# A change to a kernel

A Trainium2 kernel in raw Bass. Each change is traced through the code before it is run; then its result is given, and at the end why.

## The inputs

From the reference program:

~~~python
D_MODEL = 1024
BATCH = 1
SEQ = 512
DEPTH = 1
DEC_BATCH = 8
DEC_SEQ = 8
PAST_LEN = 4096
PAGE_SIZE = 128
D_MIX = D_MODEL
D_CONV = D_MIX // 2
D_POOL = D_MIX - D_CONV
CONV_HEADS = 8
CONV_WIDTH = 31
POOL_WINDOWS = (2, 4, 8, 16)
POOL_GROUPS = len(POOL_WINDOWS)
POOL_GROUP_DIM = D_POOL // POOL_GROUPS
POOL_MAX = max(POOL_WINDOWS)
D_FF = 2816
N_MOD = 9
HALF = 0.5
EPS = 1e-6
kernel_name = "hybrid_conformer_conv_multiscale_pool_decoder_step"
_drawn_inputs = setup_inputs
def setup_inputs(seed: int = 0) -> dict:
    key = jax.random.key(seed)
    ks = jax.random.split(key, 26)
    def nrm(k, shape, scale=1.0):
        return jax.random.normal(k, shape, jnp.float32) * scale
    def gain(k, shape):
        return 1.0 + nrm(k, shape, 0.05)
    return {
        "x_prompt": nrm(ks[0], (BATCH, SEQ, D_MODEL)),
        "x_sample": nrm(ks[1], (DEC_BATCH, DEC_SEQ, D_MODEL)),
        "state_conv": nrm(ks[2], (DEPTH, DEC_BATCH, CONV_WIDTH - 1, D_CONV), 0.5),
        "state_pool": nrm(ks[3], (DEPTH, DEC_BATCH, POOL_MAX - 1, D_POOL)),
        "c_prompt": nrm(ks[4], (BATCH, D_MODEL)),
        "c_sample": nrm(ks[5], (DEC_BATCH, D_MODEL)),
        "w_ada": nrm(ks[6], (DEPTH, D_MODEL, N_MOD * D_MODEL), 0.02),
        "b_ada": nrm(ks[7], (DEPTH, N_MOD * D_MODEL), 0.01),
        "g_ffn1": gain(ks[8], (DEPTH, D_MODEL)),
        "w_ffn1_up": nrm(ks[9], (DEPTH, D_MODEL, 2 * D_FF), D_MODEL ** -0.5),
        "w_ffn1_down": nrm(ks[10], (DEPTH, D_FF, D_MODEL), D_FF ** -0.5),
        "g_mix": gain(ks[11], (DEPTH, D_MODEL)),
        "w_in": nrm(ks[12], (DEPTH, D_MODEL, 2 * D_CONV + D_POOL), D_MODEL ** -0.5),
        "w_dw": nrm(ks[13], (DEPTH, CONV_WIDTH, D_CONV), CONV_WIDTH ** -0.5),
        "b_dw": nrm(ks[14], (DEPTH, D_CONV), 0.01),
        "ln_g": gain(ks[15], (DEPTH, D_CONV)),
        "ln_b": nrm(ks[16], (DEPTH, D_CONV), 0.01),
        "w_pool": nrm(ks[17], (DEPTH, POOL_GROUPS, POOL_GROUP_DIM, POOL_GROUP_DIM), POOL_GROUP_DIM ** -0.5),
        "pool_scale": gain(ks[18], (DEPTH, D_POOL)),
        "w_out": nrm(ks[19], (DEPTH, D_MIX, D_MODEL), D_MIX ** -0.5),
        "g_ffn2": gain(ks[20], (DEPTH, D_MODEL)),
        "w_ffn2_up": nrm(ks[21], (DEPTH, D_MODEL, 2 * D_FF), D_MODEL ** -0.5),
        "w_ffn2_down": nrm(ks[22], (DEPTH, D_FF, D_MODEL), D_FF ** -0.5),
        "g_final": gain(ks[23], (D_MODEL,)),
    }
def setup_inputs(seed=0):
    import zlib
    import numpy as np
    out = dict(_drawn_inputs(seed))
    spreads = {}
    factors = {'b_ada': 3.86,
     'g_ffn1': 5.841,
     'b_dw': 8.0,
     'ln_g': 27.686,
     'ln_b': 200.0,
     'pool_scale': 21.685,
     'g_ffn2': 6.014}
    for name, (base, spread) in spreads.items():
        noise = np.random.default_rng([zlib.crc32(name.encode()), seed]).standard_normal(out[name].shape)
        drawn = base * np.exp(spread * noise) if base else spread * noise
        out[name] = __import__('jax').numpy.asarray(drawn.astype(out[name].dtype))
    for name, factor in factors.items():
        out[name] = (out[name] * factor).astype(out[name].dtype)
    return out
~~~

## The kernel

This version passes the check below. Parts that the changes do not touch are left out, as marked.

~~~python
from contextlib import ExitStack
import concourse.bass as bass
from concourse import mybir
F32 = mybir.dt.float32
F32R = mybir.dt.float32r
ALU = mybir.AluOpType
ACT = mybir.ActivationFunctionType
P = 128
D_MODEL = 1024
SEQ = 512
DEC_BATCH = 8
DEC_SEQ = 8
# ... lines 13 to 22 left out
GROUPS = len(WINDOWS)
# ... lines 24 to 31 left out
FFN_UNITS = sum(FF_PARTS) + len(FF_PARTS) * KD // 2
FFN1 = 0
MIX = FFN1 + FFN_UNITS
GLU = tuple(MIX + n for n in (0, 2, 4, 5))
POOL_IN = tuple(MIX + n for n in (1, 3))
OUT = MIX + len(GLU) + len(POOL_IN)
# ... lines 38 to 88 left out
def plain(u):
    return u - sum(f < u for f in FAST)
# ... lines 91 to 116 left out
def trunk(nc, x_in, w_units, w_ada, w_pool, vectors, conv_state, pool_state,
          y_out, conv_p_out, pool_p_out, conv_s_out, pool_s_out):
    ctx = ExitStack()
    with ctx:
# ... lines 121 to 124 left out
        with nc.sbuf_tensor("h_hi", [P, KH, H_SLOT], F32R) as h_hi, \
                nc.sbuf_tensor("h_lo", [P, KH, H_SLOT], F32R) as h_lo:
            pass
        with nc.sbuf_tensor("ada_hi", [P, KH, H_SLOT], F32) as ada_hi, \
                nc.sbuf_tensor("ada_lo", [P, KH, H_SLOT], F32) as ada_lo:
            pass
        with ExitStack() as under:
# ... lines 132 to 137 left out
            wp_hi = alias("wp_hi", [P, GROUPS * P], F32R)
# ... lines 139 to 150 left out
        with nc.sbuf_tensor("x_hi_plain", [P, X_T1, KH, HALF], F32), \
                nc.sbuf_tensor("conv_s", [P, CONV_CHUNKS, CONV_S], F32) as conv_s, \
                nc.sbuf_tensor("pool_s", [P, GROUPS, POOL_S], F32) as pool_s, \
                nc.sbuf_tensor("sums_c", [P, POOL_P + POOL_S], F32) as sums_c, \
                nc.sbuf_tensor("last_taps", [P, TOKENS], F32) as last_taps:
            pass
        x_hi = sb("x_hi", [P, 7, KH, HALF], F32R)
        with nc.sbuf_tensor("x_lo_plain", [P, X_T1, KH, HALF], F32), \
                nc.sbuf_tensor("pooled_hi", [P, 2, TOKENS], F32R) as pooled_hi, \
                nc.sbuf_tensor("pooled_lo", [P, 2, TOKENS], F32R) as pooled_lo, \
                nc.sbuf_tensor("diag", [P, DIAGONALS, P], F32) as diag, \
                nc.sbuf_tensor("wp_raw", [P, GROUPS * P], F32) as wp_raw:
# ... lines 163 to 221 left out
        vec_in, state_in, wp_in = sem("vec_in"), sem("state_in"), sem("wp_in")
# ... lines 223 to 228 left out
        ada_used, ada_copied, ada_turned = sem("ada_used"), sem("ada_copied"), sem("ada_turned")
# ... lines 230 to 245 left out
        tile_done = (sem("tile_a_done"), sem("tile_b_done"))
# ... lines 247 to 263 left out
        wp_hi_ready, wp_lo_ready = sem("wp_hi_ready"), sem("wp_lo_ready")
# ... lines 265 to 338 left out
        def _(sp):
# ... lines 340 to 362 left out
            load_pairs(2, MIX // 2)
# ... lines 364 to 366 left out
            sp.dma_start(wp_raw[:], w_pool).then_inc(wp_in, 16)
            load_pairs(MIX // 2, OUT // 2 + 1)
            sp.wait_ge(tile_read[0], plain(OUT))
            sp.wait_ge(tile_read[1], plain(OUT))
# ... lines 371 to 390 left out
        def _(pe):
            def ada_products(s, first=0, last=ADA_QUARTERS):
                pe.wait_ge(cond_ready, 1)
                if first == 0:
# ... lines 395 to 397 left out
                    elif s in (3, 4):
                        pe.wait_ge(c11_gate, ups_before(MIX))
# ... lines 400 to 429 left out
            def unit_tile(u, t, kc, block, parts, hidden=None):
                pe.wait_ge(tile_read[t], plain(u))
# ... lines 432 to 435 left out
                mm.then_inc(tile_done[t], 1)
            def last_tile(u, kc, block, parts, n):
                pe.wait_ge(tile_read[1], plain(u))
                hi, lo = parts
                for h in range(2):
# ... lines 441 to 447 left out
                    mm.then_inc((tile_half_done, tile_done[1])[h], 1)
# ... lines 449 to 475 left out
            def unit_chunk(u, k):
                for t in range(2):
                    mm = passes(tiles[t], u % 2, up_block(t, k), x_parts, k, k == 0, k == KD - 1)
                    if k == KD - 1:
                        mm.then_inc(tile_done[t], 1)
            def unit_by_chunk(u, arrive, after=None):
                pe.wait_ge(w_lo_ready, u + 1)
                for t in range(2):
                    pe.wait_ge(tile_read[t], plain(u))
# ... lines 485 to 508 left out
            def banks_free(u):
                pe.wait_ge(tile_read[FAST[u] % 2], plain(u))
# ... lines 511 to 579 left out
            def fillers(n, count):
                pe.wait_ge(tile_read[0], plain((MIX, FFN2)[n - 1]))
# ... lines 582 to 618 left out
            def pool_product(g):
# ... lines 620 to 623 left out
                for n, (w, r) in enumerate(((wp_hi, pooled_hi), (wp_hi, pooled_lo), (wp_lo, pooled_hi))):
# ... lines 625 to 676 left out
            unit_by_chunk(MIX, lambda k: lo_at(1, k), last_products)
            ada_turn(5)
            for u in range(MIX + 1, OUT - 1):
# ... lines 680 to 683 left out
            def conv_batch(b):
                if b == 0:
                    pe.wait_ge(tile_read[1], plain(OUT))
                    pe.wait_ge(tile_read[0], plain(OUT))
# ... lines 688 to 750 left out
        def _(act):
# ... lines 752 to 759 left out
            def ada_load_first(s):
                for q in range(ADA_SLOTS):
                    ada_load(ADA_QUARTERS * s + q)
            def ada_copy(s):
                act.wait_ge(ada_used, ADA_QUARTERS * (s + 1))
                act.wait_ge(ada_turned, copies(s) - 1)
                nc.scalar.activation(ada_rows[:], ada_bank(s)[:, 0:ADA_N], ACT.Copy).then_inc(ada_copied, 1)
            def split_hi(u, first=False):
# ... lines 768 to 771 left out
                elif not first:
                    act.wait_ge(tile_done[1], plain(u) - 1)
                nc.scalar.activation(w_hi[:, side, :], w_raw[:, side, :], ACT.Copy).then_inc(w_hi_ready, 1)
            def split_hi_half(u, t):
# ... lines 776 to 778 left out
                nc.scalar.activation(w_hi[:, 0, cols], w_raw[:, 0, cols], ACT.Copy).then_inc((w_hi_half, w_hi_ready)[t], 1)
            def copy_a21(u):
# ... lines 781 to 784 left out
                nc.scalar.activation(s2_ps, quarter(u, A21), ACT.Copy).then_inc(a21_ready, 1)
            def fast_hi(u, i, source, ready):
                if u - 1 in FAST:
                    act.wait_ge(product_done, PRODUCTS * FAST[u - 1] + i + 1)
                else:
                    act.wait_ge(tile_done[i % 4 // 2], plain(u - 2 if i < 4 else u - 1) + 1)
                if i in (P_A11, P_A12, P_A22):
                    act.wait_ge(w_raw_ready[u % 2], 16 * (u // 2 + 1))
                nc.scalar.activation(slot(w_hi, i), source, ACT.Copy).then_inc(ready, 1)
# ... lines 794 to 811 left out
            def hi_t(f, n, slot_x, raw):
                act.wait_ge(t_sum, 4 * f + n)
                nc.scalar.activation(x_hi[:, slot_x], raw[:], ACT.Copy).then_inc(t_hi_ready, 1)
            def copy_p1(u):
# ... lines 816 to 822 left out
                nc.scalar.activation(p1_of(u), bank_a(u), ACT.Copy).then_inc(p1_copied, 1)
# ... lines 824 to 831 left out
            def scale_c22(u):
# ... lines 833 to 837 left out
                nc.scalar.activation(kept[:, 0:HALF_PROMPT], gate_c22[:, 1, 0:HALF_PROMPT], ACT.Copy,
                                     scale=mod[:, GATE[2 * f], 2 * j + 1, 0:1]).then_inc(c22_scaled, 1)
            def round_hidden(u):
                f, part, i, _ = UNIT_KIND[u]
                act.wait_ge(hidden_ready, ups_before(u) + 1)
                if has_sums(u) and i % 2 == 0:
                    nc.scalar.activation(h_slot(h_hi, i, X_B11), bank_b(u), ACT.Copy).then_inc(h_hi_ready, 1)
                else:
                    nc.scalar.activation(h_pair(h_hi, i), halves(tiles[FAST[u] % 2]), ACT.Copy).then_inc(h_hi_ready, 1)
            def hi_ht(pair, n, x_slot):
                act.wait_ge(ht_sum, 4 * pair + n)
                nc.scalar.activation(h_slot(h_hi, 2 * (pair % PAIRS_OF_PART), x_slot), t1_raw[:, n - 1, :],
                                     ACT.Copy).then_inc(ht_hi_ready, 1)
# ... lines 851 to 871 left out
            def load_table(function):
                act.wait_ge(consts_ready, 1)
                nc.scalar.activation(scrap, eps, function)
# ... lines 875 to 878 left out
            def round_hm(n, c):
# ... lines 880 to 887 left out
                nc.scalar.activation(at_plain(x_hi, c), by_half(hm_raw(n, c)), ACT.Copy).then_inc(hm_hi_ready, 1)
            def plain_gate(u):
                act.wait_ge(tile_done[0], plain(u) + 1)
                nc.scalar.activation(by_half(sil[:]), halves(tile_a), ACT.Silu).then_inc(tile_read[0], 1)
            def plain_round(u, local):
                act.wait_ge(tile_read[1], plain(u) + 1)
                if local == 0:
                    nc.scalar.activation(h_slot(h_hi, 0, X_B11), full[:, 0, 0:HALF], ACT.Copy).then_inc(h_hi_ready, 1)
                else:
                    nc.scalar.activation(h_pair(h_hi, 1), halves(tile_b), ACT.Copy).then_inc(h_hi_ready, 1)
# ... lines 898 to 904 left out
            def window(u, down):
# ... lines 906 to 914 left out
                if u in FIRST_FAST:
                    if f == 0:
                        ada_copy(2)
# ... lines 918 to 938 left out
                    hi_s1(following)
                    hi_s2(following)
                    if is_down(u):
                        scale_c22(u)
                    hi_s3(following)
                    if following + 1 in FAST:
                        copy_a21(following + 1)
                    hi_s4(following)
                else:
                    split_hi_half(down, 1)
            def ffn(f, norm_after):
                up, down = FFNS[f][0][2], FFNS[f][-1][3]
                load_table(ACT.Silu)
                plain_gate(up)
                hi_t(f, 1, X_T1, t1_raw)
                copy_a21(up + 2)
                plain_round(up, 0)
                hi_t(f, 2, X_T2, t2_raw)
                hi_a11(up + 2)
                hi_a12(up + 2)
                hi_s1(up + 2)
                hi_s2(up + 2)
                plain_gate(up + 1)
                hi_t(f, 3, X_T3, t3_raw)
                hi_s3(up + 2)
                copy_a21(up + 3)
                hi_s4(up + 2)
                for u in fast_of(f):
                    if f == 0 and u == FFNS[f][-1][2] + 1:
                        ada_load(ADA_LATE)
                        ada_load(ADA_LATE + 1)
                    window(u, down)
                gate_c12(down - 1)
                round_hidden(down - 1)
                if f == 0:
                    ada_load(ADA_LATE + 2)
                split_hi(down + 1)
                squares(norm_after, down)
            def squares(n, first_unit):
                for i in range(KD // 2):
                    if i == KD // 2 - 1:
                        load_table(ACT.Sqrt)
                    square(n, 2 * i)
                    if n == 1:
                        if i % 2:
                            ada_copy(3 + i // 2)
                        ada_load(ADA_LATE + 2 * i + 3)
                    if i < KD // 2 - 1:
                        square(n, 2 * i + 1)
                    else:
                        last_square(n)
                    if n == 1 and i < KD // 2 - 1:
                        ada_load(ADA_LATE + 2 * i + 4)
                    if first_unit + i + 2 < UNITS and i < KD // 2 - 1:
                        split_hi(first_unit + i + 2)
            def ada_last_quarter(s):
                ada_load(ADA_QUARTERS * s + ADA_QUARTERS - 1)
            act.wait_ge(vec_in, 16)
            act.wait_ge(zeroed, 1)
            nc.scalar.activation(cond[:, :, 0:ROWS], vec[:, V_COND:V_ALL].rearrange("p (k r) -> p k r", r=ROWS),
                                 ACT.Silu).then_inc(cond_ready, 1)
            for c in range(KD):
                square(0, c)
            def first_copy(c):
                act.wait_ge(ada_used, c + 1)
                if c:
                    act.wait_ge(ada_turned, c)
                nc.scalar.activation(ada_rows[:], ada_ps[:, c % 2, 0:2 * P], ACT.Copy).then_inc(ada_copied, 1)
            load_table(ACT.Sqrt)
            act.wait_ge(w_raw_ready[0], 16)
            nc.scalar.activation(w_hi[:, 0, 0:UNIT // 2], w_raw[:, 0, 0:UNIT // 2], ACT.Copy).then_inc(w0_half_ready, 1)
            root(0)
            nc.scalar.activation(w_hi[:, 0, UNIT // 2:], w_raw[:, 0, UNIT // 2:], ACT.Copy).then_inc(w_hi_ready, 1)
            first_copy(0)
            for c in range(1, KD):
                first_copy(c)
                round_hm(0, c - 1)
            act.wait_ge(w_raw_ready[1], 16)
            nc.scalar.activation(w_hi[:, 1, 0:UNIT // 2], w_raw[:, 1, 0:UNIT // 2], ACT.Copy).then_inc(w1_half_ready, 1)
            round_hm(0, KD - 1)
# ... lines 1019 to 1029 stand in the diff
                if c:
                    act.wait_ge(tile_read[1], plain(GLU[c - 1]) + 1)
                nc.scalar.activation(by_half(sil[:]), halves(tile_a), ACT.Sigmoid).then_inc(tile_read[0], 1)
            def pool_input(g):
                u, t = POOL_IN[g // 2], g % 2
                act.wait_ge(pads_ready, 1)
                act.wait_ge(state_in, 32)
                act.wait_ge(tile_done[t], plain(u) + 1)
                nc.scalar.activation(split2(pool_p[:, g, POOL_PAD:]), prompt(tiles[t]), ACT.Copy)
                nc.scalar.activation(split2(pool_s[:, g, POOL_PAD * DEC_BATCH:]), sample(tiles[t]),
                                     ACT.Copy).then_inc(tile_read[t], 1)
            def pool_scale(g):
                w = WINDOWS[g]
                act.wait_ge(window_ready, g + 1)
                if g >= 2:
                    act.wait_ge(pooled_lo_ready, g - 1)
                s = sums[:, g % 2, :]
                m = by_half(mean_in[g % 2])
                nc.scalar.activation(prompt(m), split2(s[:, POOL_PAD:POOL_P]), ACT.Copy, scale=1.0 / w)
                nc.scalar.activation(sample(m), split2(s[:, POOL_P + POOL_PAD * DEC_BATCH:]), ACT.Copy,
                                     scale=1.0 / w).then_inc(scaled_ready, 1)
            def pool_round(g):
                act.wait_ge(pooled_ready, g + 1)
                if g >= 2:
                    act.wait_ge(pmix_done, g - 1)
                nc.scalar.activation(pooled_hi[:, g % 2, :], mean_in[g % 2], ACT.Copy).then_inc(pooled_hi_ready, 1)
            def pmix_read(g):
                act.wait_ge(pmix_done, g + 1)
                if g >= 2:
                    act.wait_ge(pmix_lo_ready, g - 1)
                nc.scalar.activation(by_half(full[:, g % 2, :]), halves(stat_ps), ACT.Copy,
                                     scale=col(V_PSC + g)).then_inc(pmix_full, 1)
            def pmix_round(g):
                act.wait_ge(pmix_full, g + 1)
                if g == 0:
                    act.wait_ge(tile_done[1], plain(OUT))
                nc.scalar.activation(at_plain(x_hi, g), by_half(full[:, g % 2, :]), ACT.Copy).then_inc(pmix_hi_ready, 1)
            def diagonal(n):
                if n < DIAGONALS:
                    act.wait_ge(ident_ready, 1)
                else:
                    act.wait_ge(diag_used, n - DIAGONALS + 1)
                w = V_WDW + LAST * WIDTH + PE_TAP0 + n
                nc.scalar.activation(diag[:, n % DIAGONALS, :], ident[:], ACT.Copy, scale=col(w)).then_inc(diag_ready, 1)
            def diagonals(b):
                for n in range(DIAGONALS * b, min(DIAGONALS * (b + 1), PE_TAPS)):
                    diagonal(n)
            def tap_scale(j):
                k = SEED_TAPS + j
                act.wait_ge(tile_read[1], plain(GLU[LAST]) + 1)
                if j >= 2:
                    act.wait_ge(pool_tap, j - 1)
                t, w = by_half(tap_raw[:, j % 2, :]), col(V_WDW + LAST * WIDTH + k)
                nc.scalar.activation(prompt(t), split2(conv_p[:, LAST, k:k + SEQ]), ACT.Copy, scale=w)
# ... lines 1084 to 1090 stand in the diff
            glu_gate(1)
            diagonals(0)
            pool_scale(0)
            pool_round(0)
            split_hi(MIX + 4)
            pool_scale(1)
            pool_input(2)
            pool_round(1)
            pool_input(3)
            split_hi(MIX + 5)
            glu_gate(2)
            pool_scale(2)
            pmix_read(0)
            split_hi(OUT)
            pool_scale(3)
            pool_round(2)
            glu_gate(3)
            load_table(ACT.Sqrt)
            pmix_read(1)
            pool_round(3)
            pmix_round(0)
            pmix_round(1)
            tap_scale(0)
            tap_scale(1)
            pmix_read(2)
            pmix_round(2)
            diagonals(1)
            tap_scale(2)
            tap_scale(3)
            pmix_read(3)
            pmix_round(3)
            tap_scale(4)
            diagonal(10)
            tap_scale(5)
            diagonal(11)
            tap_scale(6)
            diagonal(12)
            diagonal(13)
            tap_scale(7)
            diagonal(14)
            tap_scale(8)
            ada_copy(6)
            diagonal(15)
            tap_scale(9)
            tap_scale(10)
            split_hi(OUT + 1)
            for a in range(ADA_QUARTERS * 8 - 1, ADA_QUARTERS * 8 + 1):
                ada_load(a)
            act.wait_ge(pmix_lo_ready, GROUPS)
            for c in range(CONV_CHUNKS):
                act.wait_ge(ln_centred, c + 1)
                nc.scalar.activation(four[c], v[:, c, :], ACT.Square).then_inc(ln_sq_ready, 1)
            ada_load(ADA_QUARTERS * 8 + 1)
            act.wait_ge(ln_var_mm, 1)
            nc.scalar.activation(rms[:, 0, :], ln_sums_ps, ACT.Sqrt, scale=1.0 / D_CONV, bias=eps).then_inc(ln_std_ready, 1)
            load_table(ACT.Silu)
            def vmix_round(c):
                act.wait_ge(vmix_full, c + 1)
                nc.scalar.activation(at_plain(x_hi, GROUPS + c), by_half(four[c]), ACT.Copy).then_inc(vmix_hi_ready, 1)
            for c in range(CONV_CHUNKS):
                act.wait_ge(ln_scaled, c + 1)
                nc.scalar.activation(four[c], v[:, c, :], ACT.Silu, scale=col(V_LNG + c),
                                     bias=col(V_LNB + c)).then_inc(vmix_full, 1)
                vmix_round(c)
                if c == 0:
                    ada_copy(7)
                    ada_load(ADA_QUARTERS * 8 + 2)
            squares(2, OUT)
            ada_last_quarter(8)
            act.wait_ge(state_out, 16 * 4)
            norm(2, FFN2 + 1)
            ada_copy(8)
            ffn(1, 3)
            for c in Y_POOL:
                nc.scalar.activation(full[:, c % 2, :], x[:, c, :], ACT.Copy, scale=col(V_GF + c)).then_inc(y_scaled, 1)
                if c == Y_POOL[0]:
                    root(3)
            act.wait_ge(r_copy_ready, 1)
            nc.scalar.activation(mean_b, tile_a.rearrange("p h n -> p (h n)")[:, 0:TOKENS], ACT.Copy).then_inc(y_scaled, 1)
        @block.vector
        def _(dve):
# ... lines 1172 to 1254 left out
            def plain_hidden(u, local):
                dve.wait_ge(tile_done[1], plain(u) + 1)
                dve.wait_ge(tile_read[0], plain(u) + 1)
# ... lines 1258 to 1273 left out
            def first_t1(u):
                dve.wait_ge(tile_read[1], plain(u) + 1)
# ... lines 1276 to 1420 left out
            def residual(u, m, t, e, s):
                ps = tiles[t]
                xm = by_half(x[:, m, :]) if isinstance(m, int) else by_half(x[:, bass.ds(m, 1), :].rearrange("p o n -> p (o n)"))
                dve.wait_ge(tile_done[t], plain(u) + 1)
# ... lines 1425 to 1430 left out
            def last_residual(u, n, s):
                m = KD - 1
                for h in range(2):
                    ps, xm = tile_b[:, h, 0:HALF], x[:, m, HALF * h:HALF * (h + 1)]
                    dve.wait_ge(*((tile_half_done, n) if h == 0 else (tile_done[1], plain(u) + 1)))
# ... lines 1436 to 1550 left out
            def glu(c):
# ... lines 1552 to 1555 left out
                dve.wait_ge(tile_read[0], plain(u) + 1)
                dve.wait_ge(tile_done[1], plain(u) + 1)
# ... lines 1558 to 1565 left out
            def conv_start(c):
                win_p, win_s, w = window(c, 0)
                dve.wait_ge(tile_read[1], plain(GLU[c]) + 1)
# ... lines 1569 to 1590 left out
            def last_seeds():
                ps_p, ps_s = split2(seed_prompt_ps), split2(seed_sample_ps)
                dve.wait_ge(tile_read[1], plain(GLU[LAST]) + 1)
# ... lines 1594 to 1656 left out
        def _(pool):
# ... lines 1658 to 1763 left out
            split_lo(MIX, 0)
            hm_lows(1, MIX + 1, whole=True)
            pool.wait_ge(tile_done[1], plain(MIX))
            nc.gpsimd.memset(conv_p[:, :, 0:CONV_PAD], 0.0)
            nc.gpsimd.memset(pool_p[:, :, 0:POOL_PAD], 0.0).then_inc(pads_ready, 1)
            split_lo(MIX + 2, 0)
            pool.wait_ge(wp_hi_ready, 1)
            nc.gpsimd.tensor_tensor(wp_lo[:], wp_raw[:], wp_hi[:].bitcast(F32), ALU.subtract).then_inc(wp_lo_ready, 1)
            def window_sums(g):
                pool.wait_ge(tile_read[g % 2], plain(POOL_IN[g // 2]) + 1)
# ... lines 1774 to 1817 left out
            split_lo(MIX + 3, 1)
# ... lines 1819 to 1821 left out
            split_lo(MIX + 4, 0)
            window_means(1)
            split_lo(MIX + 5, 1)
# ... lines 1825 to 1871 left out
def kernel(**inputs):
# ... lines 1873 to 1879 left out
    mixer_tiles = [None] * (OUT - MIX)
    for c, u in enumerate(GLU):
        mixer_tiles[u - MIX] = (CONV_CHUNKS + c, c)
    for n, u in enumerate(POOL_IN):
        mixer_tiles[u - MIX] = (2 * (CONV_CHUNKS + n), 2 * (CONV_CHUNKS + n) + 1)
# ... lines 1885 to 1926 left out
~~~

## The check

Each version is built for the chip and then run in the instruction-level simulator with its race detector on. The run must end, and the outputs must be finite and agree with the reference within bounds. A version can fail by a data race, a semaphore race, a deadlock, NaN or inf, wrong values, a read of memory that it has not written, or a refusal by the build. The simulator fills memory that was never written with NaN and refuses most reads of bytes that still belong to an earlier tile. The race detector takes semaphore waits and drains, with what follows from them, as order. Queue order serves between TensorE's matmuls and transposes, except in the row-tile case below; on another engine it does not order a compute instruction's write after an earlier compute instruction's read, whatever the distance. It also counts as data races, when nothing orders them, two engines on one PSUM bank and 32-partition quadrant, reads included; two matmuls from different row tiles of one tiling mode into one bank and quadrant; and two Pool instructions in which different Q7 cores both read or both write the same 16 partitions, the cores being counted from each operand's start partition. A wait on an engine's compute instruction covers its earlier compute instructions. Most reads of SBUF or PSUM bytes last written under another tensor's name are refused, padding included.

## Change 1, to the kernel above

~~~diff
--- before.py
+++ after.py
@@ -1019,11 +1019,8 @@
             nc.scalar.activation(w_hi[:, 1, UNIT // 2:], w_raw[:, 1, UNIT // 2:], ACT.Copy).then_inc(w_hi_ready, 1)
             ffn(0, 1)
             norm(1, MIX + 1)
+            load_table(ACT.Sigmoid)
             ada_copy(5)
-            ada_load_first(6)
-            act.wait_ge(wp_in, 16)
-            act.wait_ge(tile_done[1], plain(MIX))
-            nc.scalar.activation(wp_hi[:], wp_raw[:], ACT.Copy).then_inc(wp_hi_ready, 1)
             def glu_gate(c):
                 u = GLU[c]
                 act.wait_ge(tile_done[0], plain(u) + 1)
@@ -1084,7 +1081,10 @@
                 nc.scalar.activation(sample(t), split2(conv_s[:, LAST, DEC_BATCH * k:DEC_BATCH * (k + DEC_SEQ)]),
                                      ACT.Copy, scale=w).then_inc(tap_scaled, 1)
             glu_gate(0)
+            ada_load_first(6)
             split_hi(MIX + 2)
+            act.wait_ge(wp_in, 16)
+            nc.scalar.activation(wp_hi[:], wp_raw[:], ACT.Copy).then_inc(wp_hi_ready, 1)
             pool_input(0)
             pool_input(1)
             split_hi(MIX + 3)
~~~

### Trace

1. The diff, hunk by hunk.
 - Hunk 1, additions: `load_table(ACT.Sigmoid)` after `norm(1, MIX + 1)`. It touches `scrap`, `eps` and `consts_ready`.
 - Hunk 1, removals before the mixer functions: `ada_load_first(6)`, the waits `wp_in` >= 16 and `tile_done[1]` >= `plain(MIX)`, and the `wp_hi` copy with `wp_hi_ready`.
 - Hunk 2: `ada_load_first(6)` now follows `glu_gate(0)`. After `split_hi(MIX + 2)` come the `wp_in` wait and the copy. The `tile_done[1]` wait does not return.

2. `load_table` runs `act.wait_ge(consts_ready, 1)` and then `nc.scalar.activation(scrap, eps, function)`. The same operands are used by `load_table(ACT.Sqrt)` before `root(0)`, so `eps` is written and the wait is already met. Does Sigmoid spoil the next instruction? `ada_copy(5)` is a Copy, and the Trainium skill's ScalarE page lists copy as filler in every set. `norm(1, ...)` is already queued in front, and later Sqrt work has its own `load_table(ACT.Sqrt)`. No value changes.

3. Does the `wp_hi` write lose its guard against matmuls still reading `h_hi`? `wp_hi` is allocated in the space under the freed `h_hi`/`h_lo`, and the removed wait covered the last down unit. `glu_gate(0)` has `u = GLU[0] = MIX` and waits for `tile_done[0]` >= `plain(MIX) + 1`. That increment comes from the last chunk of MIX tile 0, in `unit_chunk(MIX, KD - 1)`. The down products precede it on TensorE, where the Trainium skill's tensor page has matmuls completing in program order. A wait on it covers them. It is at least as late as `tile_done[1]` at `plain(MIX)`. `split_hi(MIX + 2)` may add `tile_done[1]` >= `plain(MIX + 2) - 1 = plain(MIX) + 1`, if its branch takes that path, but the first wait is enough.

4. Was the removed wait also guarding `glu_gate(0)`? It writes `sil`, read by VectorE in `plain_hidden` of the first FFN. Those hidden values fed matmuls that finished before MIX tile 0, so the gate's own wait reaches them. `tile_a` is covered by the same wait.

5. Does the later `wp_hi_ready` close a cycle? Pool runs `split_lo(MIX, 0)`, `hm_lows(1, MIX + 1, whole=True)`, the pads, `split_lo(MIX + 2, 0)`, and only then `pool.wait_ge(wp_hi_ready, 1)`. ScalarE needs MIX finished for `glu_gate(0)`; its low parts are issued by Pool before that wait. ScalarE then issues `split_hi(MIX + 2)`, which Pool's `split_lo(MIX + 2, 0)` can use, and then the copy. Pool's `window_sums(0)` comes after the wait and needs `pool_input(0)`, which ScalarE issues after the copy. The order is acyclic.

6. `wp_raw` is loaded on SP before `load_pairs(MIX // 2, ...)`, so `wp_in` = 16 does not depend on mixer weight slots freed later. The source bytes are written under that name, and the wait still stands directly before the copy. Readers of `wp_hi`: Pool waits for `wp_hi_ready`; the wait in `pool_product` is left out. The first `pooled_hi` comes from `pool_round(0)`, still later on ScalarE than the copy.

7. Can delaying the section 6 loads starve TensorE? Section 8 shows loads 31 and 32 issued in the late range, while `ada_copy(6)` needs `ada_used` = 28 and no other printed ScalarE load covers 27 to 30. `ada_load_first(6)` covers 24 to 26, three slots. Those three loads precede `ada_copy(6)` in both versions. The danger is a section 6 product before MIX tile 0 ends. `ada_copy(5)` needs `ada_used` = 24, quarters 0 to 23. `last_products` belongs inside MIX, and `ada_turn(5)` follows it. The body of `last_products` is left out; its position before `ada_turn(5)` agrees with section 5. Products 24 to 26 in the later units would only wait for loads that ScalarE issues after MIX, before `split_hi(MIX + 2)`.

8. Could MIX + 1 products hold ScalarE at `split_hi(MIX + 2)`? Its printed threshold is MIX done, and the loads are already issued by then. Slot reuse by load 26 needs at most the use of quarter 23, already required by `ada_copy(5)`. The DMA queue and slots keep their relative order with `wp_hi`.

9. Weighing: no printed line yields a race or a cycle. The riskiest access is the `wp_hi` write over former hidden bytes, closed by `act.wait_ge(tile_done[0], plain(u) + 1)` in `glu_gate(0)`. The remaining doubt is the unprinted product order on TensorE. The forecast is a pass.

Verdict before the run: it passes the check (chance of passing: 88 in 100).

### Result

The version passed the check. It also gave the right result on a Trainium2 chip.

## Why change 1 passed

A near version failed with a data race:

~~~text
RaceCondition: Single-core race (core 0)
WRITE(wp_hi) without proper synchronization with prior op READ(ada_hi) which is PE instruction #3210, but this WRITE is only synchronized with PE instructions through #3142.
Prior Instruction I-3960 :  PE Matmult out=[dt.float32@ada_ps_set+98816:[[1024, 32], [1, 256]]] in=[dt.float32@ada_hi_set+7936:[[8192, 128], [1, 256]], dt.float32@cond_set+160:[[256, 128], [1, 32]]] start_tensor_calc=False stop_tensor_calc=False tile_size=(128, 32) tile_position=(0, 96)  update:S[ada_used]++1
[cut]
~~~

From that version to this one:

~~~diff
--- before.py
+++ after.py
@@ -1021,7 +1021,4 @@
             norm(1, MIX + 1)
             load_table(ACT.Sigmoid)
-            act.wait_ge(wp_in, 16)
-            act.wait_ge(tile_done[1], plain(MIX))
-            nc.scalar.activation(wp_hi[:], wp_raw[:], ACT.Copy).then_inc(wp_hi_ready, 1)
             ada_copy(5)
             def glu_gate(c):
@@ -1087,4 +1084,6 @@
             ada_load_first(6)
             split_hi(MIX + 2)
+            act.wait_ge(wp_in, 16)
+            nc.scalar.activation(wp_hi[:], wp_raw[:], ACT.Copy).then_inc(wp_hi_ready, 1)
             pool_input(0)
             pool_input(1)
~~~

The exposed access is the `wp_hi` write. Its bytes are reused space: the message shows that they overlap `ada_hi`, which the ada matmuls read, besides the former hidden parts.

In the near version the copy stood before `ada_copy(5)`, behind `act.wait_ge(tile_done[1], plain(MIX))`. The message says that the write is only synchronized with PE instructions through #3142. The matmul that reads `ada_hi` is #3210 and increments `ada_used`. Likely it is a section 5 product, since `ada_copy(5)` is the next wait on that semaphore.

Here `ada_copy(5)` stands first, with `act.wait_ge(ada_used, ADA_QUARTERS * (s + 1))` at s = 5. A wait on an engine's compute instruction covers its earlier compute instructions (a rule of the check), so the later write is ordered after those reads. The earlier passing kernel was protected by the same call. It also had the `tile_done[1]` wait, which this version drops. `glu_gate(0)` supplies `act.wait_ge(tile_done[0], plain(u) + 1)` with `u = MIX`, which also follows the last down products. The Trainium skill's TensorE page states that matmuls complete in program order.

The version passed in the simulator and gave the right result on a chip.

The trace in hindsight. The forecast was right. Step 3 decided it: `tile_done[0]` >= `plain(MIX) + 1` does replace the dropped `tile_done[1]` wait for the down products. It considered only the former `h_hi`/`h_lo` bytes and never asked about `ada_hi`, the tensor in the message. Steps 7 and 8 took `ada_copy(5)` only as a matter of load supply, not as the guard of the write. Step 4's reader of `sil`, step 6's wait in `pool_product`, and step 7's numbers 24, 28 and 31 rest on left-out lines. The pass settles that the new order of section 6 loads does not hang; step 7's left-out product order is still not shown.

To carry over. When a copy into aliased space moves, list every tensor that shared those bytes, with its last reader on each engine. Check that a wait covering each such reader stands before the copy, even a wait inside a neighbouring helper such as `ada_copy(5)`.
